# A change to a kernel

A Trainium2 kernel in raw Bass for eight cores. Each change is traced through the code before it is run; then its result is given, and at the end why.

## The inputs

From the reference program:

~~~python
D_MODEL = 1024
BATCH = 8
SEQ = 2048
DEPTH = 4
DEC_BATCH = 128
DEC_SEQ = 4
PAST_LEN = 16384
PAGE_SIZE = 128
N_AB = (DEPTH + 1) // 2
N_C = DEPTH // 2
D_POOL = D_MODEL // 2
POOL_WINDOWS = (2, 4, 8, 16)
N_POOL_GROUPS = len(POOL_WINDOWS)
POOL_GROUP = D_POOL // N_POOL_GROUPS
POOL_HIST = max(POOL_WINDOWS) - 1
D_GMLP = D_MODEL // 2
GMLP_CHUNK = 128
H_GMLP = 4
GMLP_HEAD = D_GMLP // H_GMLP
D_IN_AB = D_POOL + 2 * D_GMLP
D_MIX_AB = D_POOL + D_GMLP
D_CONV = D_MODEL
CONV_WIDTH = 31
CONV_HIST = CONV_WIDTH - 1
D_FF = 4 * D_MODEL
EPS = 1e-6
kernel_name = 'pool_gmlp_conformer_hybrid_step'
def setup_inputs(seed: int = 0) -> dict:
    key = jax.random.key(seed)
    ks = jax.random.split(key, 24)
    f32 = jnp.float32
    def nrm(k, shape, s):
        return s * jax.random.normal(k, shape, f32)
    return {
        'x_prompt': nrm(ks[0], (BATCH, SEQ, D_MODEL), 1.0),
        'x_sample': nrm(ks[1], (DEC_BATCH, DEC_SEQ, D_MODEL), 1.0),
        'state_pool': nrm(ks[2], (N_AB, DEC_BATCH, POOL_HIST, D_POOL), 1.0),
        'state_conv': nrm(ks[3], (N_C, DEC_BATCH, CONV_HIST, D_CONV), 0.5),
        'norm_mix': 1.0 + nrm(ks[4], (DEPTH, D_MODEL), 0.02),
        'norm_ffn': 1.0 + nrm(ks[5], (DEPTH, D_MODEL), 0.02),
        'norm_final': 1.0 + nrm(ks[6], (D_MODEL,), 0.02),
        'ab_w_in': nrm(ks[7], (N_AB, D_MODEL, D_IN_AB), D_MODEL ** -0.5),
        'ab_pool_w': nrm(ks[8], (N_AB, N_POOL_GROUPS, POOL_GROUP, POOL_GROUP), POOL_GROUP ** -0.5),
        'ab_pool_scale': 1.0 + nrm(ks[9], (N_AB, D_POOL), 0.02),
        'ab_ln_g': 1.0 + nrm(ks[10], (N_AB, D_GMLP), 0.02),
        'ab_ln_b': nrm(ks[11], (N_AB, D_GMLP), 0.02),
        'ab_ws': nrm(ks[12], (N_AB, H_GMLP, GMLP_CHUNK, GMLP_CHUNK), GMLP_CHUNK ** -0.5),
        'ab_bs': 1.0 + nrm(ks[13], (N_AB, H_GMLP, GMLP_CHUNK), 0.02),
        'ab_w_out': nrm(ks[14], (N_AB, D_MIX_AB, D_MODEL), D_MIX_AB ** -0.5),
        'c_w_pw1': nrm(ks[15], (N_C, D_MODEL, 2 * D_CONV), D_MODEL ** -0.5),
        'c_w_dw': nrm(ks[16], (N_C, CONV_WIDTH, D_CONV), CONV_WIDTH ** -0.5),
        'c_b_dw': nrm(ks[17], (N_C, D_CONV), 0.02),
        'c_ln_g': 1.0 + nrm(ks[18], (N_C, D_CONV), 0.02),
        'c_ln_b': nrm(ks[19], (N_C, D_CONV), 0.02),
        'c_w_pw2': nrm(ks[20], (N_C, D_CONV, D_MODEL), D_CONV ** -0.5),
        'ffn_w1': nrm(ks[21], (DEPTH, D_MODEL, D_FF), D_MODEL ** -0.5),
        'ffn_w2': nrm(ks[22], (DEPTH, D_FF, D_MODEL), D_FF ** -0.5),
    }
~~~

## The kernel

This version passes the check below. Parts that the changes do not touch are left out, as marked.

~~~python
import numpy as np
import concourse.bass as bass
import concourse.mybir as mybir
from concourse.bass_utils import run_bass_kernel_spmd
F32 = mybir.dt.float32
BF16 = mybir.dt.bfloat16
U8 = mybir.dt.uint8
AF = mybir.ActivationFunctionType
ALU = mybir.AluOpType
NCORES = 8
D = 1024
SEQ = 2048
NS = 64
NSEQ = 16
NTOK = SEQ + NS
DEPTH = 4
EPS = 1e-6
CW = 31
PAGE = 8192
NB = 64
# ... lines 21 to 27 stand in the diff
PC_NFIN = 64
PC_PSCALE = 72
PC_BDW = 80
PC_CLG = 208
# ... lines 32 to 41 left out
    def up(self, key, by=1):
        self.n += by
        self.points[key] = self.n
        return self.sem, by
    def at(self, key):
        return self.sem, self.points.get(key, 0) if self.points.get("counting") else self.points[key]
# ... lines 48 to 51 left out
    def wait_ge(self, sem, val):
        if val > self.seen.get(sem.name, 0):
            self.seen[sem.name] = val
            self.e.wait_ge(sem, val)
# ... lines 56 to 58 left out
        self.of = {}
        self.freed = {}
    def take(self, key, freed, b=None):
# ... lines 62 to 64 left out
        before = self.freed.get(b)
        self.freed[b] = freed
        self.of[key] = b
# ... lines 68 to 72 left out
def write_program(tables):
# ... lines 74 to 98 left out
    w_pw2_d = din("c_w_pw2", [2, D, D])
# ... lines 100 to 109 left out
    PE, ACT, DVE, POOL, SP = (Engine(e) for e in (nc.tensor, nc.scalar, nc.vector, nc.gpsimd, nc.sync))
    def signal(name):
        return Signal(nc, name, tables.setdefault(name, {"counting": True}))
    d_const, d_blk = signal("d_const"), signal("d_blk")
    d_x = [signal("d_x%d" % i) for i in range(6)]
    d_abp, d_ws, d_hist, d_st, d_gv, d_old = (signal(n) for n in ("d_abp", "d_ws", "d_hist", "d_st", "d_gv", "d_old"))
    d_lnbc = signal("d_lnbc")
    d_w = [[signal("d_w%d_%d" % (s, j)) for j in range(2)] for s in range(4)]
    d_hc, d_shs, d_gl, d_pw2, d_sos = (signal(n) for n in ("d_hc", "d_shs", "d_gl", "d_pw2", "d_sos"))
    d_wP = [signal("d_wP%d" % j) for j in range(2)]
    d_sh = [[signal("d_sh%d_%d" % (c, j)) for j in range(2)] for c in range(8)]
    d_ev = [signal("d_ev%d" % j) for j in range(NEV)]
    d_y = signal("d_y")
    ssum = signal("ssum")
    hacc, oacc = signal("hacc"), signal("oacc")
    vacc, aacc, uacc, macc, gacc, pacc, rsum = (signal(n) for n in ("vacc", "aacc", "uacc", "macc", "gacc", "pacc", "rsum"))
    sacc, cacc, conv, lsum, csum = (signal(n) for n in ("sacc", "cacc", "conv", "lsum", "csum"))
    squared, logged, rooted = signal("squared"), signal("logged"), signal("rooted")
    relued, vgelu, acopied, ugelu, vlog, vroot, pmixed = (
# ... lines 129 to 134 stand in the diff
    halo, summed, zeroed = signal("halo"), signal("summed"), signal("zeroed")
    def sb(name, shape, dt=F32):
        return nc.alloc_sbuf_tensor(name, list(shape), dt)
    X = sb("X", [128, 8, NTOK])
    A = sb("A", [128, 8 * NTOK], BF16)
    Av = A[:].rearrange("p (c t) -> p c t", t=NTOK)
    ring = sb("ring", [128, 4, PAGE], BF16)
    pcols = sb("pcols_sb", [128, PC_N])
# ... lines 143 to 151 stand in the diff
    def wview(off, shape, dt):
        n = int(np.prod(shape)) * (4 if dt == F32 else 2)
        assert off % 4 == 0 and off + n <= WORKB, (off, n)
        ap = work[:, off:off + n].bitcast(dt)
        if len(shape) == 2:
            return ap.rearrange("p (a b) -> p a b", b=shape[1])
        if len(shape) == 3:
            return ap.rearrange("p (a b c) -> p a b c", b=shape[1], c=shape[2])
        return ap
    def rview(s, off, k, n):
        return ring[:, s, off:off + k * n].rearrange("p (k n) -> p k n", n=n)
    def pc(col):
        return pcols[:, col:col + 1]
    hids = [wview(20480 + 8192 * j, [8, 512], BF16) for j in range(2)]
    rbs = [wview(36864 + 2048 * j, [512], F32) for j in range(2)]
    Cst = wview(0, [4, 128], F32)
    wmT, wmTs = wview(2048, [4, 128], BF16), wview(3072, [4, 64], BF16)[0:64]
    invcnt = wview(3584, [4, 16], F32)
    zb = wview(3840, [4, 512], BF16)
    maskT, bdmask = wview(3840, [128], F32), wview(4352, [64], F32)[0:64]
    u_s, tmp_s = wview(5888, [4, NS], F32), wview(6912, [4, NS], F32)
    a_ext, as_ext = wview(7936, [4, 15 + 512], F32), wview(7936, [4, NSEQ, 19], F32)
    a_cmp = wview(16368, [4, NS], F32)
    vf = wview(17392, [4, 512], F32)
    lng_bc, lnb_bc = vf[:, 1, :], vf[:, 2, :]
    pbufs = [wview(25584 + 2108 * j, [527], F32) for j in range(2)]
    tmp = wview(29800, [512], F32)
    u = wview(31848, [4, 512], F32)
# ... lines 180 to 198 stand in the diff
    stage = ring[:, 2:4, :].rearrange("p a (c q s) -> p (a c) q s", q=8, s=SEQ // 8)
    Dv = ring[:].rearrange("p a n -> p (a n)").bitcast(F32).rearrange("p (c q s) -> p c q s", q=8, s=SEQ // 8)
    VA, U, OUT = 1, 2, 3
    PW1 = (0, 1)
# ... lines 203 to 208 left out
    def ps_mean(t):
        return 4 + 2 * (t % 2)
# ... lines 211 to 249 left out
    def x_ready(key, half=1):
# ... lines 251 to 258 left out
    def oct_(ap):
        return ap.rearrange("p (s q) -> p q s", q=8)
    def by8(ap):
        return ap.rearrange("p (q s) -> p q s", q=8)
    def smp(ap):
        return ap.rearrange("p (c t) -> p c t", t=NS)
    def cv(c, t):
        return Dv[:, c, :, 64 * t:64 * t + 64]
    def conv_landed(eng, l, blk):
        for j in range(NEV):
            eng.wait_ge(*d_ev[j].at((l, max(b for b in range(blk + 1) if b % NEV == j))))
    def last_x(l, t):
        return ("o", l - 1, 3, t, 7)
    def sp_program():
# ... lines 273 to 275 left out
        SP.e.dma_start(out=pcols[:], in_=pcols_d).then_inc(*d_const.up("pcols", 16))
# ... lines 277 to 299 left out
            SP.wait_ge(*d_st.at((l, "s")))
        for l in (1, 3):
            SP.wait_ge(*d_gl.at((l, "p")))
        SP.wait_ge(*d_old.at(3))
# ... lines 304 to 310 stand in the diff
    def sp_ab(l):
        i = l // 2
        SP.e.dma_start(out=nps_old[i], in_=sp_tm[i, :, 4:15, :]).then_inc(*d_old.up(l, 16))
        SP.wait_ge(*vnorm.at((l, 3, 3)))
        SP.e.dma_start(out=lng_bc, in_=lng_d[i].partition_broadcast(128)).then_inc(*d_lnbc.up(l, 16))
        SP.e.dma_start(out=lnb_bc, in_=lnb_d[i].partition_broadcast(128)).then_inc(*d_lnbc.up(l, 16))
# ... lines 317 to 327 left out
        SP.e.dma_start(out=nps_new[i].rearrange("(c p) t -> p c t", p=128), in_=a_cmp).then_inc(*d_st.up((l, "s"), 16))
        SP.wait_ge(*vnorm.at((l, 4, "gv")))
        SP.e.dma_start(out=gv[i], in_=vf[:NS, 0, :]).then_inc(*d_gv.up(l, 16))
    def sp_c(l):
        i = l // 2
        SP.e.dma_start(out=ncs_old[i], in_=sc_tm[i, :, 4:30, :]).then_inc(*d_old.up(l, 16))
        SP.wait_ge(*glu.at((l, 4, 7)))
        SP.e.dma_start(out=ncs_new[i], in_=gl).then_inc(*d_gl.up((l, "s"), 16))
        SP.wait_ge(*stgs.at(l))
        SP.wait_ge(*zeroed.at((l, "new")))
        with nc.allow_non_contiguous_dma(reason="16 new columns"):
            for q in range(4):
                for ii in range(8):
                    SP.e.dma_start(out=gsP[q:128:8, ii:NB:8, 4, :],
                                   in_=stg_s[16 * ii:16 * ii + 16, :, q, :]).then_inc(*d_shs.up(l, 16))
        for c in range(8):
            shuffle_in(SP, 0, l, c, 0, NSH)
        SP.wait_ge(*glu.at((l, "new", 7)))
        with nc.allow_non_contiguous_dma(reason="small state rows"):
            SP.e.dma_start(out=ncp[i], in_=gl[:, :, 0:32]).then_inc(*d_gl.up((l, "p"), 16))
        for blk in range(NB):
# ... lines 349 to 356 left out
            SP.e.dma_start(out=Dv[16 * ii:16 * ii + 16, c, :, :], in_=evs[blk % NEV]).then_inc(*d_ev[blk % NEV].up((l, blk), 16))
# ... lines 358 to 363 left out
    def load(page, j, key, dst, src):
        POOL.e.dma_start(out=dst, in_=src).then_inc(*d_w[page][j].up(key, 16))
# ... lines 366 to 386 left out
    def pool_program():
# ... lines 388 to 394 left out
        POOL.e.dma_start(out=blk8[:], in_=blk8_d.rearrange("p (c r) -> p c r", r=8)).then_inc(*d_blk.up("blk", 16))
        for l in range(DEPTH):
            (pool_ab if l % 2 == 0 else pool_c)(l)
            if l % 2 == 0:
# ... lines 399 to 403 left out
                POOL.wait_ge(*pacc.at(("p", l, 4, 7)))
                load_w2(l, 1)
            else:
                POOL.wait_ge(*silued.at((l, 3, 3)))
                load_w1(l, 0)
                POOL.wait_ge(*silued.at((l, 3, 5)))
                load_w2(l, 0)
                POOL.wait_ge(*silued.at((l, 3, 7)))
# ... lines 412 to 415 left out
            for q in (2, 3):
                POOL.wait_ge(*hacc.at((l, q - 2, 4, 7)))
                load_w1(l, q)
                POOL.wait_ge(*oacc.at(("o", l, q - 2, 4, 7)))
                load_w2(l, q)
            if l + 1 < DEPTH:
# ... lines 422 to 427 left out
                POOL.wait_ge(*oacc.at(("o", l, 2, 4, 7)))
                if l % 2 == 0:
                    load_pw1(l + 1, 1)
                else:
                    load_u(l + 1)
                    POOL.wait_ge(*hacc.at((l, 3, 4, 7)))
                    load_out(l + 1)
                    POOL.wait_ge(*oacc.at(("o", l, 3, 4, 7)))
                    load_w1(l + 1, 0)
# ... lines 437 to 448 stand in the diff
                POOL.wait_ge(*halo.at((l, T)))
            else:
                POOL.wait_ge(*d_hist.at(l))
            for g in range(4):
# ... lines 453 to 459 left out
                else:
                    cur, L = as_ext[:, g], 19
                    fin, *bufs = [b[:, 0:NSEQ * 19].rearrange("p (s l) -> p s l", l=19)
# ... lines 463 to 478 left out
    def shuffle_in(eng, j, l, c, i0, i1):
        eng.wait_ge(*glu.at((l, 3, c)))
# ... lines 481 to 483 left out
    def load_wP(l, c):
        POOL.e.dma_start(out=wPs[c % 2], in_=wP_d[l // 2, :, 8 * c:8 * c + 8, :]).then_inc(*d_wP[c % 2].up((l, c), 16))
    def pool_c(l):
        i = l // 2
        POOL.wait_ge(*oacc.at(("o", l - 1, 3, 4, 7)))
        POOL.wait_ge(*hid.at((l - 1, 3, 4, 7)))
        POOL.wait_ge(*d_gv.at(l - 1))
        POOL.e.memset(gsP[:, :, 4, :], 0.0).then_inc(*zeroed.up((l, "new")))
        POOL.e.memset(gluP[:, :, 0:HALO], 0.0).then_inc(*zeroed.up((l, "halo")))
        POOL.e.dma_start(out=gsP[:, :, 0:4, :], in_=scP[i]).then_inc(*d_hc.up(l, 16))
        load_wP(l, 0)
        load_wP(l, 1)
# ... lines 496 to 505 stand in the diff
        pe_norm(("a", 0, 0))
        for l in range(DEPTH):
            (pe_ab if l % 2 == 0 else pe_c)(l)
            pe_ffn(l)
    def pe_take(key, sig, point, b=None):
        b, before = banks.take(key, (sig, point), b)
        if before:
            PE.wait_ge(*before[0].at(before[1]))
        return b
    def pe_norm(key):
        n = TILES[key[2]].n
        b = pe_take(("n",) + key, logged, key)
        PE.wait_ge(*added.at(key))
        PE.e.matmul(psum[:, b, :n], lhsT=ones_b[:], rhs=norm_dst(key)[:, 0, :], start=True, stop=True).then_inc(*ssum.up(key))
    def mm8(out, lhs, rhs):
        for k in range(8):
            ins = PE.e.matmul(out, lhsT=lhs(k), rhs=rhs(k), start=(k == 0), stop=(k == 7), skip_group_check=True)
        return ins
    def pe_project(acc, key, w, ti):
        t = TILES[ti]
        for o in range(8):
            if ti < 4 or o == 0:
                b = pe_take(key + (o if ti < 4 else 7,), xnew, key + (o if ti < 4 else 7,))
            cols = psum[:, b, :] if ti < 4 else smp(psum[:, b, :])[:, o, :]
            ins = mm8(cols, lambda k: w[:, k, o * 128:(o + 1) * 128], lambda k: Av[:, k, t.x0:t.x0 + t.n])
            if ti < 4 or o == 7:
                ins.then_inc(*acc.up(key + (o,)))
    def pe_ffn(l):
        def hidden(q, ti):
            t, p, key = TILES[ti], w1_page(l, q), ffn_norm(l, q, ti)
            w1 = rview(p, 0, 8, 1024)
            for j in range(8):
# ... lines 538 to 548 left out
                ins = mm8(cols, lambda k: w1[:, k, j * 128:(j + 1) * 128], lambda k: Av[:, k, t.x0:t.x0 + t.n])
                if ti < 4 or j == 7:
                    ins.then_inc(*hacc.up((l, q, ti, j)))
        def outer(q, ti, key=None):
# ... lines 553 to 557 left out
            for o in range(8):
# ... lines 559 to 564 left out
                ins = mm8(cols, lambda k: w2[:, k, o * 128:(o + 1) * 128], lambda k: hb[:, k, :t.n])
                if ti < 4 or o == 7:
                    ins.then_inc(*oacc.up(point))
# ... lines 568 to 580 left out
    def pe_ab_gate(l, T):
        PE.wait_ge(*vnorm.at((l, T, 3 if T < 4 else "z")))
        for hd in range(4):
            if T < 4:
                b = pe_take(("g", l, T, hd), gpart, (l, T, hd))
                for k2 in range(4):
                    ins = PE.e.matmul(psum[:, b, 128 * k2:128 * k2 + 128], lhsT=zb[:, k2, hd * 128:(hd + 1) * 128],
                                      rhs=wmT[:, hd, :], start=(k2 == 0), stop=(k2 == 3), skip_group_check=True)
                ins.then_inc(*gacc.up((l, T, hd)))
# ... lines 590 to 592 left out
            ins = PE.e.matmul(smp(psum[:, b, :])[:, hd, :], lhsT=zb[:NS, 0, hd * 128:(hd + 1) * 128], rhs=wmTs[:, hd, :],
                              start=(hd == 0), stop=(hd == 3), skip_group_check=True)
            if hd == 3:
                ins.then_inc(*gacc.up((l, 4, 3)))
    def pe_ab_mix(l, T):
        t, pw = TILES[T], rview(U, 4096, 4, 128)
        PE.wait_ge(*d_w[U][1].at((l, "u")))
        for g in range(4):
# ... lines 601 to 603 left out
            ins = PE.e.matmul(psum[:, b, :] if T < 4 else smp(psum[:, b, :])[:, g, :], lhsT=pw[:, g, :],
                              rhs=Av[:, g, t.x0:t.x0 + t.n], start=True, stop=True, skip_group_check=True)
            ins.then_inc(*macc.up((l, T, g)))
    def pe_ab(l):
        w_v, w_a, w_u = rview(VA, 0, 8, 512), rview(VA, 4096, 8, 512), rview(U, 0, 8, 512)
        def four(acc, name, freed, T, w, mix=False):
            t = TILES[T]
            for c in range(4):
                if mix and c == 2 and T < 4:
                    pe_ab_mix(l, T - 1)
                if T < 4:
                    b = pe_take((name, l, T, c), freed, (l, T, c))
                elif c == 0:
                    b = pe_take((name, l, 4, 3), freed, (l, "cmp") if freed is acopied else (l, 4, 3))
                cols = psum[:, b, :] if T < 4 else smp(psum[:, b, :])[:, c, :]
                ins = mm8(cols, lambda k: w[:, k, c * 128:(c + 1) * 128], lambda k: Av[:, k, t.x0:t.x0 + t.n])
                if T < 4 or c == 3:
                    ins.then_inc(*acc.up((l, T, c)))
            if mix and T == 4:
                pe_ab_mix(l, 3)
        def proj(ti, key=None):
# ... lines 625 to 630 left out
        for T in range(5):
# ... lines 632 to 656 left out
    def pe_c(l):
        w_c, w_s = rview(PW1[0], 0, 8, D), rview(PW1[1], 0, 8, D)
        for ti in MIXT:
            t, h = TILES[ti], norm_dst(("c", l, ti))
            for c in range(8):
                if ti in C_NORM and c == 5:
                    pe_norm(("c", l, C_NORM[ti]))
                if ti < 4:
                    b1 = pe_take(("c", l, ti, c), glu, (l, ti, c) if ti < 3 else (l, "new", c))
                    b2 = pe_take(("s", l, ti, c), sigm, (l, ti, c))
                elif c == 0:
                    b1 = pe_take(("c", l, 4, 7), glu, (l, 4, 7))
                    b2 = pe_take(("s", l, 4, 7), sigm, (l, 4, 7))
# ... lines 670 to 674 left out
                ins = mm8(o2, lambda k: w_s[:, k, c * 128:(c + 1) * 128], lambda k: h[:, k, :])
                if ti < 4 or c == 7:
                    ins.then_inc(*sacc.up((l, ti, c)))
                ins = mm8(o1, lambda k: w_c[:, k, c * 128:(c + 1) * 128], lambda k: h[:, k, :])
                if ti < 4 or c == 7:
                    ins.then_inc(*cacc.up((l, ti, c)))
# ... lines 681 to 687 stand in the diff
                            skip_group_check=True)
                PE.wait_ge(*convsq.at((l, t, c)))
                PE.e.matmul(psum[:, ps_sq(t), :], lhsT=mean_b[:], rhs=sqb[t % 2], start=(c == 0), stop=(c == 7),
                            skip_group_check=True).then_inc(*lsum.up((l, t, c)))
        PE.wait_ge(*zeroed.at((l, "halo")))
        PE.wait_ge(*d_hc.at(l))
        PE.wait_ge(*d_shs.at(l))
        for blk in range(NB):
            c = blk // 8
            if blk % 8 == 0:
                PE.wait_ge(*d_sh[c][0].at((l, NSH - 1)))
                PE.wait_ge(*d_sh[c][1].at((l, 7)))
            if blk % 2 == 0:
                b = pe_take(("cv", l, blk // 2), convw, (l, blk + 1), blk // 2 % 3)
# ... lines 702 to 708 stand in the diff
            for d in range(ND):
# ... lines 710 to 746 stand in the diff
        act_squares(("a", 0, 0), 0)
        act_squares(("a", 0, 0), 1)
        act_root(("a", 0, 0))
        for l in range(DEPTH):
# ... lines 751 to 762 left out
    def act_log(key):
        n = TILES[key[2]].n
        ACT.wait_ge(*ssum.at(key))
        if key in norm_before:
            ACT.wait_ge(*normed.at(norm_before[key] + (7,)))
        ACT.e.activation(out=norm_rt(key)[:, :n], in_=psum[:, banks.of[("n",) + key], :n], func=AF.Ln, scale=1.0 / D,
                         bias=eps_t[:, 0:1]).then_inc(*logged.up(key))
    def act_exp(key):
        ACT.wait_ge(*logged.at(key))
        ACT.e.activation(out=norm_rt(key), in_=norm_rt(key), func=AF.Exp, scale=-0.5).then_inc(*rooted.up(key))
# ... lines 773 to 777 left out
        for n, (q, ti, j) in enumerate(evictions):
# ... lines 779 to 803 left out
    def act_ab_mix(l, T):
        t = TILES[T]
        for g in range(4):
            ACT.wait_ge(*macc.at((l, T, g)))
            ps = psum[:, banks.of["m", l, T, g], :] if T < 4 else smp(psum[:, banks.of["m", l, 4, 3], :])[:, g, :]
            ACT.e.activation(out=Av[:, g, t.x0:t.x0 + t.n], in_=ps, func=AF.Identity, scale=pc(PC_PSCALE + l // 2 * 4 + g)
                             ).then_inc(*pmixed.up((l, T, g)))
    def act_ab(l):
        ACT.wait_ge(*d_const.at("pcols"))
        def gelu_u(T):
            for c in range(4) if T < 4 else [3]:
# ... lines 815 to 819 left out
                if T < 4:
                    out, ps = u[:, c, :], psum[:, banks.of["u", l, T, c], :]
                else:
                    out, ps = u_s, smp(psum[:, banks.of["u", l, 4, 3], :])[:, 0:4, :]
                ACT.e.activation(out=out, in_=ps, func=AF.Gelu).then_inc(*ugelu.up((l, T, c)))
        for T in range(5):
# ... lines 826 to 837 left out
            if T == 4:
# ... lines 839 to 842 left out
                ps = smp(psum[:, banks.of["a", l, 4, 3], :])[:, 0:4, :]
                ACT.e.activation(out=as_ext[:, :, :, 15:19], in_=ps.rearrange("p c (s j) -> p c s j", j=4), func=AF.Copy
                                 ).then_inc(*acopied.up((l, 4)))
                ACT.e.activation(out=a_cmp, in_=ps, func=AF.Copy).then_inc(*acopied.up((l, "cmp")))
# ... lines 847 to 871 left out
    def act_c(l):
        i = l // 2
        n = 0
        for ti in MIXT:
            for c in range(8) if ti < 4 else [7]:
# ... lines 877 to 884 left out
                if n >= 2:
                    ACT.wait_ge(*glu.at(gates[n - 2]))
                ps, sg = psum[:, banks.of["s", l, ti, c], :], sgs[n % 2]
                ACT.e.activation(out=by8(sg) if ti < 4 else sg, in_=oct_(ps) if ti < 4 else ps, func=AF.Sigmoid
                                 ).then_inc(*sigm.up((l, ti, c)))
                gates = (gates if n else []) + [(l, ti, c) if ti < 3 or ti == 4 else (l, "new", c)]
# ... lines 891 to 893 left out
            if ti == 4:
                ACT.wait_ge(*glu.at((l, 4, 7)))
                ACT.e.activation(out=stg_s, in_=gl.rearrange("p c (s q) -> p c q s", q=4), func=AF.Copy
                                 ).then_inc(*stgs.up(l))
        def squares(c, pair):
            for t in pair:
                if c or t >= 2:
                    ACT.wait_ge(*lsum.at((l, t, c - 1) if c else (l, t - 2, 7)))
                ACT.e.activation(out=by8(sqb[t % 2]), in_=cv(c, t), func=AF.Square).then_inc(*convsq.up((l, t, c)))
        for blk in range(NB):
            ACT.wait_ge(*conv.at((l, blk | 1)))
# ... lines 905 to 915 stand in the diff
        squares(7, (0, 1))
# ... lines 917 to 923 stand in the diff
                ACT.wait_ge(*cstat.at((l, t)))
                ACT.e.activation(out=rs[t % 2], in_=rs[t % 2], func=AF.Ln, bias=eps_t[:, 0:1]).then_inc(*clog.up((l, t)))
            for t in tiles:
# ... lines 927 to 938 stand in the diff
            squares(c, (2, 3))
# ... lines 940 to 967 stand in the diff
    def dve_program():
        DVE.e.memset(ones_b[:], 1.0).then_inc(*ready.up("ones"))
        DVE.e.memset(mean_b[:], 1.0 / D).then_inc(*ready.up("mean"))
        DVE.e.memset(eps_t[:], EPS).then_inc(*ready.up("eps"))
        dve_add_chunks(("a", 0, 0))
# ... lines 973 to 979 left out
    def dve_ws(l):
        DVE.wait_ge(*d_abp.at(l))
        DVE.wait_ge(*d_ws.at(l))
        DVE.e.tensor_tensor(out=wmT, in0=wmT, in1=maskT.unsqueeze(1).to_broadcast([128, 4, 128]), op=ALU.mult
                            ).then_inc(*ready.up(("wmT", l)))
        DVE.e.tensor_tensor(out=wmTs, in0=wmTs, in1=bdmask.unsqueeze(1).to_broadcast([64, 4, 64]), op=ALU.mult
                            ).then_inc(*ready.up(("ws", l)))
    def dve_add_chunks(key):
        sq = norm_dst(key)
        DVE.wait_ge(*squared.at(key + (8,)))
        for w in (4, 2, 1):
            if w < 4:
                DVE.wait_ge(*added.at(key + (2 * w,)))
            DVE.e.tensor_tensor(out=sq[:, 0:w, :], in0=sq[:, 0:w, :], in1=sq[:, w:2 * w, :], op=ALU.add
                                ).then_inc(*added.up(key + (w,) if w > 1 else key))
    def dve_apply(key, c):
# ... lines 996 to 1000 left out
        DVE.e.scalar_tensor_tensor(out=out, in0=x, scalar=pc(norm_gain(key) + c), in1=r, op0=ALU.mult, op1=ALU.mult
                                   ).then_inc(*normed.up(key + (c,)))
    def dve_add(sig, key, ti):
        t, o = TILES[ti], key[-1]
        DVE.wait_ge(*sig.at(key))
        ps = psum[:, banks.of[key], :]
        if ti < 4:
# ... lines 1008 to 1013 stand in the diff
            if q == 0:
                DVE.wait_ge(*xnew.at(("p", l, ti, 7)))
# ... lines 1016 to 1024 stand in the diff
                t, key = TILES[ti], ffn_norm(l, q, ti)
                hb = hids[(5 * q + ti) % 2]
                for j in range(8) if ti < 4 else [7]:
                    DVE.wait_ge(*relued.at((l, q, ti, j)))
                    if q or ti > 1:
                        m = 5 * q + ti - 2
                        DVE.wait_ge(*oacc.at(("o", l, m // 5, m % 5, 7)))
                    DVE.e.tensor_tensor(out=hb[:, j, :] if ti < 4 else hb[:, :, :NS],
                                        in0=psum[:, banks.of["h", l, q, ti, j], :] if ti < 4 else smp(psum[:, banks.of["h", l, q, ti, j], :]),
                                        in1=rbs[n % 2] if ti < 4 else smp(rbs[n % 2]), op=ALU.mult).then_inc(*hid.up((l, q, ti, j)))
# ... lines 1035 to 1059 left out
    def dve_ab_gate(l, T):
        i, t = l // 2, TILES[T]
        for hd in range(4):
            DVE.wait_ge(*gacc.at((l, T, hd if T < 4 else 3)))
            DVE.wait_ge(*ready.at(("cst", l)))
            if T < 4:
                ps, cst, out = psum[:, banks.of["g", l, T, hd], :].rearrange("p (k t) -> p k t", t=128), Cst[:, hd, :], tmp
                cst, out = cst.unsqueeze(1).to_broadcast([128, 4, 128]), tmp.rearrange("p (k t) -> p k t", t=128)
                to, uu = tmp, u[:, hd, :]
            else:
                ps = smp(psum[:, banks.of["g", l, 4, 3], :])[:, hd, :].rearrange("p (s j) -> p s j", j=4)
# ... lines 1071 to 1083 left out
    def dve_ab_pooled(l, T):
        t = TILES[T]
        DVE.wait_ge(*uacc.at((l, T, 3)))
        for g in range(4):
# ... lines 1088 to 1090 left out
            if T == 4:
                fin = fin[:, 0:NSEQ * 19].rearrange("p (s l) -> p s l", l=19)
                DVE.e.scalar_tensor_tensor(out=po.rearrange("p (s j) -> p s j", j=4), in0=fin[:, :, 15:19],
                                           scalar=1.0 / (2 << g), in1=as_ext[:, g, :, 15:19], op0=ALU.mult,
                                           op1=ALU.subtract).then_inc(*pooledr.up((l, T, g)))
                continue
            DVE.e.scalar_tensor_tensor(out=po, in0=fin[:, 15:527], scalar=1.0 / (2 << g), in1=a_ext[:, g, 15:527],
                                       op0=ALU.mult, op1=ALU.subtract
                                       ).then_inc(*pooledr.up((l, T, g, "mean") if T == 0 else (l, T, g)))
            if T == 0:
                DVE.wait_ge(*pooledr.at((l, 0, g, "mean")))
# ... lines 1102 to 1106 left out
    def dve_ab(l):
        i = l // 2
        for T in range(5):
# ... lines 1110 to 1123 left out
            for k2 in range(ns):
                if T:
                    DVE.wait_ge(*gacc.at((l, T - 1, 3)))
                DVE.e.tensor_scalar(out=zb[:m, k2, :], in0=vf[:m, k2, :], scalar1=mv[:m, k2, 0:1], scalar2=vr[:m, k2:k2 + 1],
                                    op0=ALU.subtract, op1=ALU.mult).then_inc(*vnorm.up((l, T, k2) if T < 4 else (l, T, "z")))
            if T == 4:
                DVE.wait_ge(*d_lnbc.at(l))
                DVE.e.scalar_tensor_tensor(out=vf[:m, 0, :], in0=vf[:m, 0, :], scalar=mv[:m, 0, 0:1], in1=lng_bc[:m, :],
                                           op0=ALU.subtract, op1=ALU.mult).then_inc(*vnorm.up((l, 4, "g")))
                DVE.wait_ge(*vnorm.at((l, 4, "g")))
                DVE.e.scalar_tensor_tensor(out=vf[:m, 0, :], in0=vf[:m, 0, :], scalar=vr[:m, 0:1], in1=lnb_bc[:m, :],
                                           op0=ALU.mult, op1=ALU.add).then_inc(*vnorm.up((l, 4, "gv")))
                dve_add_chunks(keys[0])
# ... lines 1137 to 1147 stand in the diff
                DVE.wait_ge(*d_abp.at(l))
                for hd in range(4):
                    DVE.e.scalar_tensor_tensor(out=Cst[:, hd, :], in0=psum[:, banks.of["rs", l], 128 * hd:128 * hd + 128],
                                               scalar=pc(PC_GLB + 4 * i + hd), in1=Cst[:, hd, :], op0=ALU.mult, op1=ALU.add
# ... lines 1152 to 1154 left out
    def dve_c(l):
        i = l // 2
        DVE.wait_ge(*oacc.at(("o", l - 1, 3, 4, 7)))
        n = 0
        for ti in MIXT:
            for c in range(8) if ti < 4 else [7]:
# ... lines 1161 to 1168 left out
                ps, sg = psum[:, banks.of["c", l, ti, c], :], sgs[n % 2]
                n += 1
                if ti == 4:
                    DVE.e.tensor_tensor(out=gl, in0=smp(ps), in1=smp(sg), op=ALU.mult).then_inc(*glu.up((l, 4, c)))
                    continue
                DVE.e.tensor_tensor(out=stage[:, c, :, 64 * ti:64 * ti + 64], in0=oct_(ps), in1=by8(sg), op=ALU.mult
                                    ).then_inc(*glu.up((l, ti, c)))
                if ti == 3:
                    if c == 0:
                        DVE.wait_ge(*d_gl.at((l, "s")))
                        DVE.wait_ge(*stgs.at(l))
# ... lines 1180 to 1191 stand in the diff
            for t in pair:
                if c or t >= 2:
                    DVE.wait_ge(*lsum.at((l, t, c - 1) if c else (l, t - 2, 7)))
# ... lines 1195 to 1200 stand in the diff
                                in1=b.unsqueeze(2).to_broadcast([128, 32, NSEQ]), op=ALU.add
# ... lines 1202 to 1213 stand in the diff
        copies(7, (0, 1))
        def variance(t):
            DVE.wait_ge(*meansq.at((l, t)))
# ... lines 1217 to 1267 stand in the diff
        DVE.e.tensor_tensor(out=rs_s, in0=psum[:, b, NS:2 * NS], in1=rs_s, op=ALU.subtract
                            ).then_inc(*cstat.up((l, "s", "var")))
        DVE.e.tensor_tensor(out=Ds, in0=Ds, in1=psum[:, b, 0:NS].unsqueeze(1).to_broadcast([128, 8, NS]), op=ALU.subtract
                            ).then_inc(*cstat.up((l, "s", "sub")))
        DVE.wait_ge(*croot.at((l, "s")))
# ... lines 1273 to 1285 stand in the diff
    pool_program()
    sp_program()
    for t in tables.values():
        t["counting"] = False
# ... lines 1290 to 1378 left out
~~~

## The check

Each version is built for the chip and then run in the instruction-level simulator with its race detector on. The run must end, and the outputs must be finite and agree with the reference within bounds. A version can fail by a data race, a semaphore race, a deadlock, NaN or inf, wrong values, a read of memory that it has not written, or a refusal by the build. The simulator fills memory that was never written with NaN and refuses most reads of bytes that still belong to an earlier tile.

## Change 1, to the kernel above

~~~diff
--- before.py
+++ after.py
@@ -21,7 +21,7 @@
 ND = 5
 HALO = 4
 GC = HALO + SEQ // 8
-NEV = 5
+NEV = 7
 NSH = 5
 PC_NMIX = 0
 PC_NFFN = 32
@@ -129,6 +129,7 @@
         signal(n) for n in ("relued", "vgelu", "acopied", "ugelu", "vlog", "vroot", "pmixed"))
     sigm, stgs, convw, convsq, meansq, silued, clog, croot = (
         signal(n) for n in ("sigm", "stgs", "convw", "convsq", "meansq", "silued", "clog", "croot"))
+    warmed = signal("warmed")
     ready, added, normed, hid, xnew = (signal(n) for n in ("ready", "added", "normed", "hid", "xnew"))
     vstat, vnorm, pooledr, gpart, gated = (signal(n) for n in ("vstat", "vnorm", "pooledr", "gpart", "gated"))
     glu, built, cvcopy, cstat, cnorm, csamp = (signal(n) for n in ("glu", "built", "cvcopy", "cstat", "cnorm", "csamp"))
@@ -143,9 +144,9 @@
     ones_b = sb("ones_b", [128, 128], BF16)
     mean_b = sb("mean_b", [128, 128], BF16)
     blk8 = sb("blk8_sb", [128, 16, 8], BF16)
-    eps_t = sb("eps_t", [128, 1])
+    eps_t, warm = sb("eps_t", [128, 1]), sb("warm", [128, 1])
     n_rt, s_rt = sb("n_rt", [128, 512]), sb("s_rt", [128, NS])
-    WORKB = 41728
+    WORKB = 40960
     work = sb("work", [128, WORKB], U8)
     psum = nc.alloc_psum_tensor("psum", [128, 8, 512], F32)
     banks = Banks()
@@ -180,19 +181,18 @@
     st6, mv, vr = wview(40040, [4, 6], F32), wview(40136, [4, 2], F32), wview(40168, [4], F32)
     fbufs = [ring[:, 2, 4608 + 1054 * j:5662 + 1054 * j].bitcast(F32) for j in range(3)] + [pbufs[1]]
     hs = [wview(8192 * j, [8, 512], BF16) for j in range(2)]
-    hs_s = wview(26624, [8, NS], BF16)
     pw2 = wview(0, [8, D], BF16)
     gluP = A[:, 0:NB * GC].rearrange("p (b s) -> p b s", s=GC)
     gsP = wview(16384, [NB, ND, NSEQ], BF16)
-    sgs = [wview(27648 + 2048 * j, [512], F32) for j in range(2)]
-    stg_s = wview(31744, [8, 4, NSEQ], BF16)
-    gl = wview(33792, [8, NS], F32)
+    gl, hs_s = wview(26624, [8, NS], F32), wview(28672, [8, NS], BF16)
+    stg_s = wview(29696, [8, 4, NSEQ], BF16)
+    sgs = [wview(30720 + 2048 * j, [512], F32) for j in range(2)]
     csv = wview(26624, [NB, NSEQ], F32)
-    evs = [wview(30720 + 1024 * j, [256], F32) for j in range(NEV)]
-    sqb = [wview(35840 + 1024 * j, [512], BF16) for j in range(2)]
+    evs = [wview(off + 1024 * j, [256], F32) for off, n in ((30720, 3), (12288, 4)) for j in range(n)]
+    sqb = [wview(33792 + 1024 * j, [512], BF16) for j in range(2)]
     cvb = [n_rt[:, 256 * j:256 * j + 256].bitcast(BF16) for j in range(2)]
-    dgs = [wview(37888 + 1280 * j, [ND, 128], BF16) for j in range(2)]
-    wPs = [wview(40448 + 640 * j, [8, ND * 8], BF16) for j in range(2)]
+    dgs = [wview(35840 + 1280 * j, [ND, 128], BF16) for j in range(3)]
+    wPs = [wview(39680 + 640 * j, [8, ND * 8], BF16) for j in range(2)]
     rs = [wview(16384 + 2048 * j, [512], F32) for j in range(2)]
     Ds, rs_s = wview(20480, [8, NS], F32), wview(24576, [NS], F32)
     cvb_s, sqb_s = wview(22528, [8, NS], BF16), wview(23552, [8, NS], BF16)
@@ -304,7 +304,7 @@
     def sp_ab_params(l):
         i = l // 2
         if l > 0:
-            SP.wait_ge(*csum.at(("p", l - 1, 3, 7)))
+            SP.wait_ge(*csum.at(("p", l - 1, 4, 7)))
         for dst, src in ((Cst, bs_d[i].partition_broadcast(128)), (maskT, maskT_d), (bdmask, bdmask_d),
                          (invcnt, invcnt_d)):
             SP.e.dma_start(out=dst, in_=src).then_inc(*d_abp.up(l, 16))
@@ -437,12 +437,12 @@
     def pool_ws(l):
         i = l // 2
         if l > 0:
-            POOL.wait_ge(*csum.at(("p", l - 1, 3, 7)))
+            POOL.wait_ge(*csum.at(("p", l - 1, 4, 7)))
         POOL.e.dma_start(out=wmT, in_=wsT_d[i].rearrange("h s t -> s h t")).then_inc(*d_ws.up(l, 16))
         POOL.e.dma_start(out=wmTs, in_=wsTs_d[i].rearrange("h s t -> s h t")).then_inc(*d_ws.up(l, 16))
     def pool_ab(l):
         if l > 0:
-            POOL.wait_ge(*csum.at(("p", l - 1, 3, 7)))
+            POOL.wait_ge(*csum.at(("p", l - 1, 4, 7)))
         POOL.e.memset(a_ext[:, :, 0:15], 0.0).then_inc(*halo.up((l, 0)))
         for T in range(5):
             if T < 4:
@@ -496,10 +496,13 @@
         for c in range(8):
             shuffle_in(POOL, 1, l, c, NSH, 8)
         POOL.wait_ge(*cacc.at((l, 3, 7)))
-        POOL.e.dma_start(out=pw2, in_=w_pw2_d[i].rearrange("(kc p) n -> p kc n", p=128)).then_inc(*d_pw2.up(l, 16))
+        pw2_v = w_pw2_d[i].rearrange("(kc p) n -> p kc n", p=128)
+        POOL.e.dma_start(out=pw2[:, 0:6, :], in_=pw2_v[:, 0:6, :]).then_inc(*d_pw2.up((l, 0), 16))
         for c in range(2, 8):
             POOL.wait_ge(*built.at((l, 8 * c - 9)))
             load_wP(l, c)
+        conv_landed(POOL, l, NB - 1)
+        POOL.e.dma_start(out=pw2[:, 6:8, :], in_=pw2_v[:, 6:8, :]).then_inc(*d_pw2.up((l, 1), 16))
     def pe_program():
         PE.wait_ge(*ready.at("ones"))
         PE.wait_ge(*ready.at("mean"))
@@ -681,7 +684,7 @@
         def sums(c, pair):
             for t in pair:
                 if c == 0:
-                    pe_take(("lm", l, t), cnorm, (l, t, 1, "mean"), ps_mean(t))
+                    pe_take(("lm", l, t), cnorm, (l, t, 3, "mean"), ps_mean(t))
                     pe_take(("lq", l, t), cstat, (l, t), ps_sq(t))
                 PE.wait_ge(*cvcopy.at((l, t, c)))
                 PE.e.matmul(psum[:, ps_mean(t), :], lhsT=mean_b[:], rhs=cvb[t % 2], start=(c == 0), stop=(c == 7),
@@ -702,7 +705,7 @@
             if blk % 32 == 0:
                 pe_take(("cs", l, blk // 32), csamp, (l, "in", blk // 32), PSS)
             PE.wait_ge(*built.at((l, blk)))
-            dg = dgs[blk % 2]
+            dg = dgs[blk % 3]
             for d in range(ND):
                 PE.e.matmul(psum[:, b, 256 * (blk % 2):256 * (blk % 2) + 256], lhsT=dg[:, d, :],
                             rhs=gluP[:, blk, HALO - d:GC - d], start=(d == 0), stop=(d == ND - 1), skip_group_check=True)
@@ -710,37 +713,42 @@
                 ins = PE.e.matmul(psum[:, PSS, 16 * (blk % 32):16 * (blk % 32) + 16], lhsT=dg[:, d, :],
                                   rhs=gsP[:, blk, 4 - d, :], start=(d == 0), stop=(d == ND - 1), skip_group_check=True)
             ins.then_inc(*conv.up((l, blk)))
-            if blk % 8 == 5 and c:
-                sums(c - 1, (0, 1))
+            if blk % 8 == 1 and c > 1:
+                sums(c - 2, (0, 1))
+        sums(6, (0, 1))
         sums(7, (0, 1))
-        def group(t, o, b):
-            pe_take(("p", l, t, o), xnew, ("p", l, t, o), b)
-            mm8(psum[:, b, :], lambda k: pw2[:, k, o * 128:(o + 1) * 128],
-                lambda k: Av[:, k, 512 * t:512 * t + 512]).then_inc(*csum.up(("p", l, t, o)))
-        PE.wait_ge(*d_pw2.at(l))
-        PE.wait_ge(*silued.at((l, 0, 7)))
+        def group(t, o, b=None):
+            b = pe_take(("p", l, t, o), xnew, ("p", l, t, o), b)
+            for k in range(8):
+                if o == 0:
+                    PE.wait_ge(*silued.at((l, t, k)))
+                    PE.wait_ge(*d_pw2.at((l, k // 6)))
+                ins = PE.e.matmul(psum[:, b, :], lhsT=pw2[:, k, o * 128:(o + 1) * 128],
+                                  rhs=Av[:, k, 512 * t:512 * t + 512], start=(k == 0), stop=(k == 7), skip_group_check=True)
+            ins.then_inc(*csum.up(("p", l, t, o)))
         for o in range(8):
             group(0, o, o % 4)
             sums(o, (2, 3))
-        PE.wait_ge(*silued.at((l, 1, 7)))
         for o in range(8):
             group(1, o, o % 4)
         banks.n = 0
-        pe_norm(("f", l, 0))
-        b = pe_take(("ls", l), cstat, (l, "s", "sub"))
-        PE.wait_ge(*cvcopy.at((l, "s")))
-        PE.wait_ge(*convsq.at((l, "s")))
-        for x, src in ((0, cvb_s), (1, sqb_s)):
-            for c in range(8):
-                ins = PE.e.matmul(psum[:, b, NS * x:NS * x + NS], lhsT=mean_b[:], rhs=src[:, c, :], start=(c == 0),
-                                  stop=(c == 7), skip_group_check=True)
-        ins.then_inc(*lsum.up((l, "s")))
-        PE.wait_ge(*silued.at((l, 2, 7)))
-        pe_project(csum, ("p", l, 2), pw2, 2)
+        for o in range(8):
+            if o == 4:
+                b = pe_take(("ls", l), cstat, (l, "s", "sub"))
+                PE.wait_ge(*cvcopy.at((l, "s")))
+                PE.wait_ge(*convsq.at((l, "s")))
+                for x, src in ((0, cvb_s), (1, sqb_s)):
+                    for c in range(8):
+                        ins = PE.e.matmul(psum[:, b, NS * x:NS * x + NS], lhsT=mean_b[:], rhs=src[:, c, :], start=(c == 0),
+                                          stop=(c == 7), skip_group_check=True)
+                ins.then_inc(*lsum.up((l, "s")))
+            if o == 7:
+                pe_norm(("f", l, 0))
+            group(2, o)
+        for o in range(8):
+            group(3, o)
         PE.wait_ge(*silued.at((l, 4, 7)))
         pe_project(csum, ("p", l, 4), pw2, 4)
-        PE.wait_ge(*silued.at((l, 3, 7)))
-        pe_project(csum, ("p", l, 3), pw2, 3)
         pe_norm(("f", l, 1))
     def act_program():
         ACT.wait_ge(*ready.at("eps"))
@@ -905,11 +913,10 @@
             if blk >= NEV:
                 ACT.wait_ge(*d_ev[blk % NEV].at((l, blk - NEV)))
             else:
-                ACT.wait_ge(*d_gl.at((l, "p")))
-                ACT.wait_ge(*d_shs.at(l))
+                ACT.wait_ge(*glu.at((l, "new", 7)))
             ACT.e.activation(out=evs[blk % NEV], in_=psum[:, banks.of["cv", l, blk // 2], 256 * (blk % 2):256 * (blk % 2) + 256],
                              func=AF.Identity, bias=pc(PC_BDW + i * NB + blk)).then_inc(*convw.up((l, blk)))
-            if blk % 8 == 3 and blk > 8:
+            if blk % 8 == 7 and blk > 8:
                 conv_landed(ACT, l, blk // 8 * 8 - 1)
                 squares(blk // 8 - 1, (0, 1))
         conv_landed(ACT, l, NB - 1)
@@ -917,7 +924,7 @@
         def mean_square(t):
             ACT.wait_ge(*lsum.at((l, t, 7)))
             if t >= 2:
-                ACT.wait_ge(*cnorm.at((l, t - 2, 1)))
+                ACT.wait_ge(*cnorm.at((l, t - 2, 3)))
             ACT.e.activation(out=rs[t % 2], in_=psum[:, ps_mean(t), :], func=AF.Square).then_inc(*meansq.up((l, t)))
         def roots(tiles):
             for t in tiles:
@@ -927,12 +934,19 @@
                 ACT.wait_ge(*clog.at((l, t)))
                 ACT.e.activation(out=rs[t % 2], in_=rs[t % 2], func=AF.Exp, scale=-0.5).then_inc(*croot.up((l, t)))
         def silu(t, c):
-            ACT.wait_ge(*cnorm.at((l, t, c // 4)))
-            ACT.e.activation(out=oct_(Av[:, c, 512 * t:512 * t + 512]), in_=cv(c, t), func=AF.Silu,
+            ACT.wait_ge(*cnorm.at((l, t, c // 2)))
+            ACT.e.activation(out=by8(Av[:, c, 512 * t:512 * t + 512]), in_=cv(c, t), func=AF.Silu,
                              scale=pc(PC_CLG + 8 * i + c), bias=pc(PC_CLB + 8 * i + c)).then_inc(*silued.up((l, t, c)))
+        def preload(func, key):
+            if len(key) > 1:
+                ACT.wait_ge(*warmed.at(key[1]))
+            ACT.e.activation(out=warm[:], in_=eps_t[:], func=func).then_inc(*warmed.up(key[0]))
+        preload(AF.Ln, [(l, "ln")] + ([(l - 2, "silu")] if l > 1 else []))
         mean_square(0)
+        roots((0,))
         mean_square(1)
-        roots((0, 1))
+        roots((1,))
+        preload(AF.Silu, [(l, "silu"), (l, "ln")])
         for c in range(8):
             silu(0, c)
         for c in range(8):
@@ -940,28 +954,27 @@
             silu(1, c)
         mean_square(2)
         mean_square(3)
+        roots((2, 3))
+        for c in range(8):
+            silu(2, c)
         ACT.wait_ge(*d_sos.at(l))
         ACT.e.activation(out=sqb_s, in_=Ds, func=AF.Square).then_inc(*convsq.up((l, "s")))
         act_squares(("f", l, 0), 0)
         act_squares(("f", l, 0), 1)
-        roots((2, 3))
-        for c in range(8):
-            silu(2, c)
         for c in range(8):
             silu(3, c)
         ACT.wait_ge(*lsum.at((l, "s")))
         b = banks.of["ls", l]
         ACT.e.activation(out=rs_s, in_=psum[:, b, 0:NS], func=AF.Square).then_inc(*meansq.up((l, "s")))
-        act_log(("f", l, 0))
         ACT.wait_ge(*cstat.at((l, "s", "var")))
         ACT.e.activation(out=rs_s, in_=rs_s, func=AF.Ln, bias=eps_t[:, 0:1]).then_inc(*clog.up((l, "s")))
-        act_exp(("f", l, 0))
+        act_log(("f", l, 0))
         ACT.wait_ge(*clog.at((l, "s")))
         ACT.e.activation(out=rs_s, in_=rs_s, func=AF.Exp, scale=-0.5).then_inc(*croot.up((l, "s")))
+        act_exp(("f", l, 0))
         for c in range(8):
             ACT.wait_ge(*cnorm.at((l, "s")))
-            ACT.e.activation(out=Av[:, c, SEQ:NTOK].rearrange("p (s q) -> p q s", q=4),
-                             in_=Ds[:, c, :].rearrange("p (q s) -> p q s", q=4), func=AF.Silu,
+            ACT.e.activation(out=Av[:, c, SEQ:NTOK], in_=Ds[:, c, :], func=AF.Silu,
                              scale=pc(PC_CLG + 8 * i + c), bias=pc(PC_CLB + 8 * i + c)).then_inc(*silued.up((l, 4, c)))
         act_squares(("f", l, 1), 0)
         act_squares(("f", l, 1), 1)
@@ -1008,6 +1021,10 @@
             x = X[:, o, t.x0:t.x0 + t.n]
         else:
             x, ps = X[:, :, t.x0:t.x0 + t.n], smp(ps)
+        if sig is csum:
+            q = 8 if ti < 4 else 4
+            x = x.rearrange("p (s q) -> p s q", q=q) if ti < 4 else x.rearrange("p c (s q) -> p c s q", q=q)
+            ps = ps.rearrange("p (q s) -> p s q", q=q) if ti < 4 else ps.rearrange("p c (q s) -> p c s q", q=q)
         DVE.e.tensor_tensor(out=x, in0=ps, in1=x, op=ALU.add).then_inc(*xnew.up(key))
     def dve_ffn(l):
         def outer(q, ti, key=None):
@@ -1016,9 +1033,9 @@
             else:
                 DVE.wait_ge(*xnew.at(("o", l, q - 1, ti, 7)))
             for o in range(8) if ti < 4 else [7]:
-                dve_add(oacc, ("o", l, q, ti, o), ti)
                 if key:
                     dve_apply(key, o)
+                dve_add(oacc, ("o", l, q, ti, o), ti)
         n = 0
         for q in range(4):
             for ti in range(5):
@@ -1137,11 +1154,11 @@
             if T and l:
                 DVE.wait_ge(*xnew.at(last_x(l, T - 1)))
             for o in range(8):
-                if T:
-                    dve_add(pacc, ("p", l, T - 1, o), T - 1)
                 if T < 4:
                     for key in keys:
                         dve_apply(key, o)
+                if T:
+                    dve_add(pacc, ("p", l, T - 1, o), T - 1)
             dve_ab_pooled(l, T)
             if T == 0:
                 DVE.wait_ge(*rsum.at(l))
@@ -1180,12 +1197,12 @@
                     DVE.e.tensor_tensor(out=by8(gl[:, c, 0:32]), in0=oct_(ps)[:, :, 60:64], in1=by8(sg)[:, :, 60:64],
                                         op=ALU.mult).then_inc(*glu.up((l, "new", c)))
         def build(blk):
-            if blk >= 2:
-                DVE.wait_ge(*conv.at((l, blk - 2)))
+            if blk >= 3:
+                DVE.wait_ge(*conv.at((l, blk - 3)))
             c = blk // 8
             DVE.wait_ge(*d_wP[c % 2].at((l, c)))
             w = wPs[c % 2][:, blk % 8, :].rearrange("p (d r) -> p d r", r=8)
-            DVE.e.tensor_tensor(out=dgs[blk % 2].rearrange("p d (c r) -> p d c r", r=8),
+            DVE.e.tensor_tensor(out=dgs[blk % 3].rearrange("p d (c r) -> p d c r", r=8),
                                 in0=blk8[:].unsqueeze(1).to_broadcast([128, ND, 16, 8]),
                                 in1=w.unsqueeze(2).to_broadcast([128, ND, 16, 8]), op=ALU.mult).then_inc(*built.up((l, blk)))
         def copies(c, pair):
@@ -1195,6 +1212,8 @@
                 DVE.e.tensor_copy(by8(cvb[t % 2]), cv(c, t)).then_inc(*cvcopy.up((l, t, c)))
         def sample_in(half):
             DVE.wait_ge(*conv.at((l, 32 * half + 31)))
+            DVE.wait_ge(*d_gl.at((l, "p")))
+            DVE.wait_ge(*d_shs.at(l))
             b = pcols[:, PC_BDW + i * NB + 32 * half:PC_BDW + i * NB + 32 * half + 32]
             DVE.e.tensor_tensor(out=csv[:, 32 * half:32 * half + 32, :],
                                 in0=psum[:, PSS, :].rearrange("p (b s) -> p b s", s=NSEQ),
@@ -1202,12 +1221,13 @@
                                 ).then_inc(*csamp.up((l, "in", half)))
         DVE.wait_ge(*d_blk.at("blk"))
         build(0)
+        build(1)
         for blk in range(NB):
-            if blk + 1 < NB:
-                build(blk + 1)
+            if blk + 2 < NB:
+                build(blk + 2)
             if blk == 32:
                 sample_in(0)
-            if blk % 8 == 3 and blk > 8:
+            if blk % 8 == 7 and blk > 8:
                 conv_landed(DVE, l, blk // 8 * 8 - 1)
                 copies(blk // 8 - 1, (0, 1))
         conv_landed(DVE, l, NB - 1)
@@ -1217,51 +1237,55 @@
             DVE.wait_ge(*lsum.at((l, t, 7)))
             DVE.e.tensor_tensor(out=rs[t % 2], in0=psum[:, ps_sq(t), :], in1=rs[t % 2], op=ALU.subtract
                                 ).then_inc(*cstat.up((l, t)))
-        def four(g, t):
-            return Dv[:, 4 * g:4 * g + 4, :, 64 * t:64 * t + 64]
+        def two(g, t):
+            return Dv[:, 2 * g:2 * g + 2, :, 64 * t:64 * t + 64]
         def minus_mean(t, g):
-            DVE.e.tensor_tensor(out=four(g, t), in0=four(g, t),
-                                in1=by8(psum[:, ps_mean(t), :]).unsqueeze(1).to_broadcast([128, 4, 8, 64]), op=ALU.subtract
+            DVE.e.tensor_tensor(out=two(g, t), in0=two(g, t),
+                                in1=by8(psum[:, ps_mean(t), :]).unsqueeze(1).to_broadcast([128, 2, 8, 64]), op=ALU.subtract
                                 ).then_inc(*cnorm.up((l, t, g, "mean")))
         def times_root(t, g):
             DVE.wait_ge(*croot.at((l, t)))
             DVE.wait_ge(*cnorm.at((l, t, g, "mean")))
-            DVE.e.tensor_tensor(out=four(g, t), in0=four(g, t),
-                                in1=by8(rs[t % 2]).unsqueeze(1).to_broadcast([128, 4, 8, 64]), op=ALU.mult
+            DVE.e.tensor_tensor(out=two(g, t), in0=two(g, t),
+                                in1=by8(rs[t % 2]).unsqueeze(1).to_broadcast([128, 2, 8, 64]), op=ALU.mult
                                 ).then_inc(*cnorm.up((l, t, g)))
         def add(t, o):
             dve_add(csum, ("p", l, t, o), t)
         variance(0)
-        variance(1)
         minus_mean(0, 0)
         minus_mean(0, 1)
         times_root(0, 0)
+        minus_mean(0, 2)
         times_root(0, 1)
+        minus_mean(0, 3)
+        times_root(0, 2)
+        times_root(0, 3)
+        variance(1)
         sample_in(1)
-        minus_mean(1, 0)
-        minus_mean(1, 1)
-        times_root(1, 0)
-        times_root(1, 1)
+        for g in range(4):
+            minus_mean(1, g)
+        for g in range(4):
+            times_root(1, g)
         for o in range(8):
             copies(o, (2, 3))
             add(0, o)
         variance(2)
         variance(3)
-        for g in range(2):
+        for g in range(4):
             minus_mean(2, g)
-            add(1, 2 * g)
-            add(1, 2 * g + 1)
+            add(1, g)
+        for g in range(4):
+            times_root(2, g)
+            add(1, g + 4)
         DVE.wait_ge(*d_sos.at(l))
         DVE.e.tensor_copy(cvb_s, Ds).then_inc(*cvcopy.up((l, "s")))
-        for g in range(2):
-            times_root(2, g)
-            add(1, 2 * g + 4)
-            add(1, 2 * g + 5)
+        for g in range(4):
+            minus_mean(3, g)
+        for g in range(4):
+            times_root(3, g)
         dve_add_chunks(("f", l, 0))
-        for g in range(2):
-            minus_mean(3, g)
-        for g in range(2):
-            times_root(3, g)
+        for o in range(8):
+            add(2, o)
         b = banks.of["ls", l]
         DVE.wait_ge(*meansq.at((l, "s")))
         DVE.wait_ge(*lsum.at((l, "s")))
@@ -1273,13 +1297,11 @@
         DVE.wait_ge(*cstat.at((l, "s", "sub")))
         DVE.e.tensor_tensor(out=Ds, in0=Ds, in1=rs_s.unsqueeze(1).to_broadcast([128, 8, NS]), op=ALU.mult
                             ).then_inc(*cnorm.up((l, "s")))
+        dve_add_chunks(("f", l, 1))
         for o in range(8):
-            add(2, o)
             dve_apply(("f", l, 0), o)
-        dve_add_chunks(("f", l, 1))
+            add(3, o)
         add(4, 7)
-        for o in range(8):
-            add(3, o)
     pe_program()
     act_program()
     dve_program()
~~~

### Trace

1. Hunks in order.
- `NEV` 5→7: slots `evs`, semaphores `d_ev`.
- New signal `warmed`; new tile `warm` [128,1]; `WORKB` 40960.
- Work map: `gl`, `hs_s`, `stg_s`, `sgs`, `evs`, `sqb`, `dgs` (three), `wPs` move.
- AB parameter loads wait on `csum ("p", l-1, 4, 7)`.
- `pw2` loaded in two DMAs, both counting on `d_pw2`.
- PE: `cnorm (l,t,3,"mean")`, `dgs[blk % 3]`, later `sums`, new `group`, new order of the tail.
- ACT: first `evs` wait is `glu`; squares at `blk % 8 == 7`; `silu` unpermuted; `preload`; reordered roots.
- DVE: `dve_add` permutes for `csum`; apply before add in FFN and AB; builds two ahead; `sample_in` gains waits; `two` replaces `four`.

2. Work map in bytes. `gl` is 26624–28672, `hs_s` 28672–29696, `stg_s` 29696–30720, `sgs` 30720–34816. During the convolution `csv` is 26624–30720, `evs` 0–2 are 30720–33792, `evs` 3–6 are 12288–16384, `sqb` is 33792–35840, `dgs` 35840–39680, `wPs` 39680–40960. The end equals `WORKB`. `rbs` also ends at 36864+4096=40960, and `vr` ends at 40184. Everything fits.

3. Can ACT overwrite live bytes when it fills `evs`? For blk 0–6 it waits `glu.at((l, "new", 7))`, so DVE has read `sgs`. `evs` 3–6 lie on `hs[1]`, read by PE's pw1 matmuls; ACT waits `conv.at((l, blk | 1))`, raised by later matmuls, and the Trainium skill's TensorE page says matmuls complete in program order. The dropped `d_gl` and `d_shs` waits protected `gl` and `stg_s`, which `evs` no longer touches. `csv` does touch them, and `sample_in` now has both waits. Closed.

4. `hs_s` now sits on the front of `hids[1]`. The gate on its first write is in omitted lines; no finding is made.

5. Seven slots: ACT at blk 7 waits `d_ev[0].at((l, 0))`. The smallest `conv_landed` argument is 7 (at blk 15), so each j of 0–6 has a block. At 63 the last blocks are 57–63, one per semaphore. Each `d_ev[j]` increment is waited for before its slot is refilled. Closed.

6. `dgs`: `build(3)` waits `conv (l,0)`, `build(63)` waits `conv (l,60)`; PE uses `blk % 3`. `wPs[c%2]` is reloaded after `built (l, 8c-9)`, block 7 for c=2, the last of channel group 0. Closed.

7. Deadlock in the loop? PE at blk 17 runs `sums(0, (0,1))`, needing `cvcopy` from DVE's trip 15 and `convsq` from ACT's trip 15. DVE's trip 15 first runs `build(17)`, waiting `conv 14`. ACT's trip 15 needs `conv 15`. PE has issued both. A middle trip: at PE's blk 32 the `"cs"` take waits `csamp (l,"in",0)`; DVE reaches it after `build(34)`, which waits `conv 31`. At the end, trip 63 runs c=6, then c=7, and PE runs `sums(6)` and `sums(7)`. The counts match: PE does 0–5 in the loop, at blk 17 to 57. Closed.

8. `pw2` in two parts. Part 0 is bytes 0–12288, issued after `cacc (l,3,7)`. Part 1 is bytes 12288–16384, exactly `evs` 3–6, issued after `conv_landed(POOL, l, NB - 1)`. The bytes are safe from the evictions.

9. Is the count of part 0 unambiguous? `d_pw2.up((l, 0), 16)` gives 16 at l=1 and `d_pw2.up((l, 1), 16)` gives 32, on one semaphore. PE in `group(0, 0, 0)` waits `d_pw2.at((l, k // 6))`: 16 at k=0, 32 at k=6. Between the two DMAs POOL waits on `built` and on `d_ev`. `built` comes from DVE builds over `wPs`; `d_ev` comes from evictions. Neither producer waits on `d_pw2`, whose only printed waiter is PE in `group`, after the convolution. Nothing therefore makes part 0 complete before part 1 is issued.

10. The Trainium skill's DMA page says that a DMA raises its semaphore as up to 16 independent +1s, that two DMAs in flight sharing a semaphore can satisfy a wait before the earlier has landed, and that one queue does not order them. Here the wait for 16 can be met by, say, 12 increments of part 0 and 4 of part 1, with part 0 still partly unwritten. At l=3 the same happens with 48 and 64.

11. Could another wait close it? PE's `silued (l,0,0)` comes from ACT after the conv statistics, with no tie to part 0. `seen` in `wait_ge` only skips lower waits. Part 0 will usually land long before, during the convolution, but that is timing, not order. Elsewhere in-flight groups on one semaphore are waited at their total (`d_abp`, `d_shs`, `d_ws`), or the consumer separates them: `d_gl` "p" is issued after `glu "new"`, which waits `d_gl (l,"s")`. The suspicion stands.

12. The statistics chain: ACT does `mean_square(0)`, `roots((0,))`, `mean_square(1)`; DVE does `variance(0)`, tile 0, `variance(1)`. `times_root(0, 0)` waits `croot (l,0)`, which needs only `cstat (l,0)`. `silu(t,c)` waits `c // 2`, matching `two(g, t)`. `mean_square(2)` waits `cnorm (l,0,3)`, the last read of `rs[0]`. Closed.

13. Tail banks from `banks.n = 0`, taking them as handed out in rotation: group 2 o0–3 on 0–3, `ls` on 4, o4–6 on 5–7, the norm on 0, o7 on 1; group 3 follows from 2. Bank 4 waits `cnorm (l,2,3,"mean")`. DVE finishes `minus_mean(3, ·)` and `dve_add_chunks(("f", l, 0))` before `add(2, o)`, so the norm matmul gets `added`. ACT issues `act_squares` for it before `silu(3, ·)`. No cycle appears.

14. Values: `silu` leaves octant order (q s) in `Av`, and `dve_add` reads `csum` banks as `p s q` against `X` as `(s q)`, q=8 for a tile and 4 for samples. The permutation is undone once. `pw2` mixes channels only. Closed.

15. `preload`: l=1 has no earlier key; l=3 waits `(1, "silu")`; the Silu load waits `(l, "ln")`. `eps_t` is ready. Closed. The AB parameter waits moved to tile 4 because PE now reads `pw2` for tile 4 last.

16. Apply before add in FFN and AB: the reads inside `dve_apply` and the key choices are partly omitted; a `pacc` or `oacc` wait now comes after the apply, and no printed line shows dependence on it.

17. Weighing: the certain structural fault is `d_pw2`, where two unordered DMAs raise one semaphore and PE waits on the intermediate value 16. It is present on every schedule as a missing order and is met at the first `group` of layer 1. The unseen `hs_s` and apply-order gates rank behind it. The forecast is a semaphore race.

Verdict before the run: it fails with a semaphore race (chance of passing: 13 in 100).

### Result

The version passed the check. It also gave the right result on a Trainium2 chip.

## Why change 1 passed

A near version failed with a data race:

~~~text
RaceCondition: Single-core race (core 0)
READ(work) without proper synchronization with prior op WRITE(work) that updates d_abp to 80, but this READ only waited on d_abp >= 64. The prior op is SDMA packets on HWDGE queue of SP (qSPDynamicHW) engines 0,1,2,3,4,5,6,7,8,9,10,11,12,13,14,15 (#192 on engine 0).
Prior Instruction I-26149 :  SP DMACopy out=[dt.float32@work_set:[[10240, 128], [1, 512]]] in=[dt.float32@ab_bs_set+512:[[0, 128], [1, 512]]] queue=qSPDynamicHW mode=Copy oob_is_err=True cce_op=AluOpType.bypass single_packet=False ant_dge_precooked=True  update:S[d_abp]+=16
[cut]
~~~

From that version to this one:

~~~diff
--- before.py
+++ after.py
@@ -305,5 +305,5 @@
         i = l // 2
         if l > 0:
-            SP.wait_ge(*csum.at(("p", l - 1, 3, 7)))
+            SP.wait_ge(*csum.at(("p", l - 1, 4, 7)))
         for dst, src in ((Cst, bs_d[i].partition_broadcast(128)), (maskT, maskT_d), (bdmask, bdmask_d),
                          (invcnt, invcnt_d)):
@@ -438,10 +438,10 @@
         i = l // 2
         if l > 0:
-            POOL.wait_ge(*csum.at(("p", l - 1, 3, 7)))
+            POOL.wait_ge(*csum.at(("p", l - 1, 4, 7)))
         POOL.e.dma_start(out=wmT, in_=wsT_d[i].rearrange("h s t -> s h t")).then_inc(*d_ws.up(l, 16))
         POOL.e.dma_start(out=wmTs, in_=wsTs_d[i].rearrange("h s t -> s h t")).then_inc(*d_ws.up(l, 16))
     def pool_ab(l):
         if l > 0:
-            POOL.wait_ge(*csum.at(("p", l - 1, 3, 7)))
+            POOL.wait_ge(*csum.at(("p", l - 1, 4, 7)))
         POOL.e.memset(a_ext[:, :, 0:15], 0.0).then_inc(*halo.up((l, 0)))
         for T in range(5):
~~~

The weakest place is the start of the next layer. `pw2 = wview(0, [8, D], BF16)` covers bytes 0 to 16384 of `work`. `Cst` at 0, `wmT` at 2048, `wmTs` at 3072 and `a_ext` at 7936 lie inside it. The change makes `pe_project(csum, ("p", l, 4), pw2, 4)` PE's last reader of `pw2`. The writers therefore wait for `csum.at(("p", l - 1, 4, 7))`, raised by the last of those matmuls; the Trainium skill states that matmuls complete in program order.

The near version waited for `("p", l - 1, 3, 7)`. In the kernel before the change this was enough, because tile 3 was projected after tile 4. In the new order it passes while tile 4 still reads.

The message fits. Layer 0's four parameter loads bring `d_abp` to 64, and layer 2's first, `Cst` from `ab_bs_set+512`, brings it to 80. A READ ordered only after 64 meets that write. The READ is not named; it is likely a tile 4 matmul. The message shows only the `Cst` pair; that the `POOL` wait in `pool_ws` was also needed follows from the code and is not shown separately by a run. The deciding rule, reuse of bytes only after their last reader, comes from the code and the message.

The trace in hindsight. Step 9 went wrong: "Nothing therefore makes part 0 complete before part 1 is issued." It named `built` as a product of builds over `wPs` and stopped there. `build` also waits `d_wP[c % 2].at((l, c))`, and `load_wP` for c from 2 to 7 is issued on POOL's queue after part 0.

The Trainium skill says that for SWDGE all 16 engines post the increment, and that each lands only after that engine's earlier writes. A full `d_wP` count thus shows part 0 landed, its `d_pw2` increments included. `conv_landed(POOL, l, NB - 1)` depends on blocks built after those loads, so part 1 starts later and 16 can only mean part 0. Step 10's mix of 12 and 4 cannot occur. With it fall step 11's claims that `silued` has no tie to part 0 and that only timing orders the pair, and step 17's structural fault and forecast: `silued` follows the convolution, whose blocks were built after those `d_wP` waits. The passing version does not have that fault. How the checker itself orders the pair is not shown.

Step 15 gave the true reason for the moved waits in one sentence, without the byte ranges.

To carry over. When a change reorders the readers of a reused buffer, check that the next writer waits for the new last reader. Before calling two SWDGE loads on one semaphore unordered, follow the waits between them to any later load of the same queue that was waited for in full.
